# A change to a kernel

A Trainium2 kernel in Tile for eight cores. Each change is traced through the code before it is run; then its result is given, and at the end why.

## The inputs

From the reference program:

~~~python
D_MODEL = 1024
BATCH = 1
SEQ = 512
DEPTH = 1
DEC_BATCH = 1
DEC_SEQ = 1024
PAST_LEN = 128
GRID_W = 64
D_CONV = 256
CONV_K = 31
D_POOL = 256
POOL_WINDOWS = (2, 4, 8, 16)
N_POOL_GROUPS = len(POOL_WINDOWS)
POOL_GROUP = D_POOL // N_POOL_GROUPS
D_SC = 256
SC_K = 3
N_HEADS = 4
HEAD_DIM = 64
D_ATT = N_HEADS * HEAD_DIM
WIN_ROWS = 8
WIN_COLS = 16
Q_BLOCK_COLS = 16
KEY_BLOCK_COLS = 32
N_BRANCH = 4
D_FF = 2816
FFN_K = 3
EPS = 1e-6
NEG_INF = -1e30
OFF_A = 0
OFF_B = OFF_A + 2 * D_CONV
OFF_C = OFF_B + D_POOL
OFF_D = OFF_C + 3 * D_SC
OFF_G = OFF_D + 3 * D_ATT
D_IN = OFF_G + N_BRANCH * D_MODEL
kernel_name = 'hybrid_gated_parallel_encoder'
_drawn_inputs = setup_float32
def setup_float32(seed: int = 0) -> dict:
    key = jax.random.key(0)
    ks = jax.random.split(key, 24)
    f32 = jnp.float32
    def nrm(k, shape, s):
        return jax.random.normal(k, shape, f32) * s
    L = DEPTH
    return {
        'x_prompt': nrm(ks[0], (BATCH, SEQ, D_MODEL), 1.0),
        'x_sample': nrm(ks[1], (DEC_BATCH, DEC_SEQ, D_MODEL), 1.0),
        'norm1_g': 1.0 + nrm(ks[2], (L, D_MODEL), 0.05),
        'w_in': nrm(ks[3], (L, D_MODEL, D_IN), D_MODEL ** -0.5),
        'b_gate': nrm(ks[4], (L, N_BRANCH, D_MODEL), 0.1),
        'conv_a_w': nrm(ks[5], (L, CONV_K, D_CONV), CONV_K ** -0.5),
        'conv_a_b': nrm(ks[6], (L, D_CONV), 0.02),
        'ln_a_g': 1.0 + nrm(ks[7], (L, D_CONV), 0.05),
        'ln_a_b': nrm(ks[8], (L, D_CONV), 0.02),
        'w_out_a': nrm(ks[9], (L, D_CONV, D_MODEL), D_CONV ** -0.5),
        'pool_w': nrm(ks[10], (L, N_POOL_GROUPS, POOL_GROUP, POOL_GROUP), POOL_GROUP ** -0.5),
        'pool_scale': 1.0 + nrm(ks[11], (L, D_POOL), 0.1),
        'w_out_b': nrm(ks[12], (L, D_POOL, D_MODEL), D_POOL ** -0.5),
        'sc_w': nrm(ks[13], (L, SC_K, D_SC), SC_K ** -0.5),
        'w_out_c': nrm(ks[14], (L, D_SC, D_MODEL), D_SC ** -0.5),
        'rpb': nrm(ks[15], (L, N_HEADS, 2 * WIN_ROWS - 1, 2 * WIN_COLS - 1), 0.1),
        'w_out_d': nrm(ks[16], (L, D_ATT, D_MODEL), D_ATT ** -0.5),
        'w_o': nrm(ks[17], (L, D_MODEL, D_MODEL), D_MODEL ** -0.5),
        'norm2_g': 1.0 + nrm(ks[18], (L, D_MODEL), 0.05),
        'w_up': nrm(ks[19], (L, D_MODEL, 2 * D_FF), D_MODEL ** -0.5),
        'ffn_conv_w': nrm(ks[20], (L, FFN_K, 2 * D_FF), FFN_K ** -0.5),
        'w_down': nrm(ks[21], (L, D_FF, D_MODEL), D_FF ** -0.5),
        'final_g': 1.0 + nrm(ks[22], (D_MODEL,), 0.05),
    }
def setup_float32(seed=0):
    import zlib
    import numpy as np
    out = dict(_drawn_inputs(seed))
    spreads = {}
    factors = {'conv_a_b': 5.028, 'ln_a_g': 3.304, 'ln_a_b': 8.0, 'rpb': 8.0}
    for name, (base, spread) in spreads.items():
        noise = np.random.default_rng([zlib.crc32(name.encode()), seed]).standard_normal(out[name].shape)
        drawn = base * np.exp(spread * noise) if base else spread * noise
        out[name] = jnp.asarray(drawn.astype(out[name].dtype))
    for name, factor in factors.items():
        out[name] = (out[name] * factor).astype(out[name].dtype)
    return out
def setup_inputs():
    return {k: jnp.asarray(v).astype(jnp.bfloat16) for k, v in setup_float32(0).items()}
~~~

## The kernel

This version passes the check below. Parts that the changes do not touch are left out, as marked.

~~~python
import numpy as np
import ml_dtypes
from contextlib import ExitStack
import concourse.bass as bass
from concourse import mybir
from concourse.libnrt import PhysicalAddress, get_dma_mask_from_physical, logical_to_physical_core_id
BF = mybir.dt.bfloat16
F32 = mybir.dt.float32
AF = mybir.ActivationFunctionType
ALU = mybir.AluOpType
ET = mybir.EngineType
NEG = -1e30
NB = 13
def input_shard_spec():
    return {}
def _consts():
    bf = ml_dtypes.bfloat16
    c = {}
    c["ident"] = np.eye(128).astype(bf)
    eb = np.zeros((8, 128, 128), np.float32)
    for r in range(8):
        c0 = min(max(64 * r - 15, 0), 418)
# ... lines 23 to 34 left out
    kc = np.arange(64)
    ok = (kc[None] >= cs[:, None]) & (kc[None] < cs[:, None] + 16)
    mk = np.full((8, 2, 64, 18, 64), NEG, np.float32)
    for r in range(8):
# ... lines 39 to 71 left out
def _to_rank0(arm):
    base = arm.logical - arm.logical % 8
    phys = [logical_to_physical_core_id(base + r, arm.node_id_4 & 1, trn_type="TRN2") for r in range(8)]
    masks = [get_dma_mask_from_physical(p, phys[0]) for p in phys]
    return arm.logical % 8, PhysicalAddress.from_phys(phys[0]), masks
def kernel(tc, ins, outs):
    nc = tc.nc
    V, S, P, T, Q = nc.vector, nc.scalar, nc.gpsimd, nc.tensor, nc.sync
    cd = {k: nc.inline_tensor(v, name="c_" + k) for k, v in _consts().items()}
    tab = [nc.dram_tensor("tab%d" % i, [4, 30, 64], BF) for i in range(2)]
    groups = [list(range(8))]
    def wb(v, lo_, hi_):
        return v.with_bounds(min_val=lo_, max_val=hi_)
    def mine(k):
        return cd[k][bass.ds(pid, 1), :, :].rearrange("o p f -> (o p) f")
    with ExitStack() as es:
        es.enter_context(tc.manual_schedule(engines={ET.PE, ET.Activation, ET.DVE, ET.Pool, ET.SP}))
        wp = es.enter_context(tc.tile_pool(name="w", bufs=NB))
        gp = es.enter_context(tc.tile_pool(name="g", bufs=1))
        mix = ExitStack()
        cp = mix.enter_context(tc.tile_pool(name="c", bufs=1))
        e1 = ExitStack()
        ep = e1.enter_context(tc.tile_pool(name="e1", bufs=1))
        tp = e1.enter_context(tc.tile_pool(name="t1", bufs=2))
        ps = es.enter_context(tc.tile_pool(name="ps", bufs=4, space=bass.MemoryType.PSUM))
        def mm():
            return ps.tile([128, 512], F32, name="mm", tag="mm", bufs=3)
        def gt():
            return ps.tile([128, 512], F32, name="gt", tag="gt", bufs=2)
        def tb():
            return ps.tile([128, 1024], BF, name="tb", tag="tb", bufs=1)
        def sp_():
            return ps.tile([128, 1024], F32, name="sp", tag="sp", bufs=1)
        xp, xs = ins["x_prompt"][0], ins["x_sample"][0]
        x_t2 = ep.tile([128, 1024], BF, name="x_t2")
        x_t1 = ep.tile([128, 1024], BF, name="x_t1")
        ident = gp.tile([128, 128], BF, name="ident")
        eb = cp.tile([128, 128], BF, name="eb")
        stg = ep.tile([128, 4, 128], BF, name="stg")
        eps = gp.tile([128, 1], F32, name="eps")
        V.memset(eps[:], 1e-6)
        ones = gp.tile([128, 128], BF, name="ones")
        V.memset(ones[:], 1.0)
        V.memset(x_t1[96:128, :], 0.0)
        V.memset(stg[:], 0.0)
        scr = gp.tile([128, 1], F32, name="scr")
        def table(f):
            S.activation(scr[:], eps[:], f)
        table(AF.Sqrt)
        Q.dma_start(out=ident[:], in_=cd["ident"][:])
        pid = nc.partition_id()
        lo = pid >= 1
        hi = pid >= 7
        S.dma_start(out=x_t2[:], in_=xs[bass.ds(pid * 128, 128), :])
        c0 = wb(pid * 64 - lo * 15 - hi * 15, 0, 418)
        Q.dma_start(out=x_t1[0:94, :], in_=xp[bass.ds(c0, 94), :])
        Q.dma_start(out=stg[0:8, 0, :], in_=ins["norm1_g"].rearrange("o (c p) -> (o c) p", p=128))
        P.dma_start(out=x_t1[94:109, :], in_=xs[bass.ds(wb(pid * 128 - lo * 15, 0, 881), 15), :])
        P.dma_start(out=x_t1[109:124, :], in_=xs[bass.ds(wb(pid * 128 + 128 - hi * 128, 0, 896), 15), :])
        S.dma_start(out=eb[:], in_=mine("eb"))
        P.dma_start(out=stg[0:62, 1, :], in_=ins["conv_a_w"][0].rearrange("k (c p) -> (k c) p", p=128))
        for r0, r1, nme in ((62, 64, "conv_a_b"), (70, 72, "ln_a_g"), (72, 74, "ln_a_b"), (74, 76, "pool_scale"), (76, 84, "norm2_g")):
            P.dma_start(out=stg[r0:r1, 1, :], in_=ins[nme].rearrange("o (c p) -> (o c) p", p=128))
        P.dma_start(out=stg[64:70, 1, :], in_=ins["sc_w"][0].rearrange("k (c p) -> (k c) p", p=128))
        P.dma_start(out=stg[84:116, 1, :], in_=ins["b_gate"][0].rearrange("o (c p) -> (o c) p", p=128))
        P.dma_start(out=stg[116:124, 1, :], in_=ins["final_g"].rearrange("(c p) -> c p", p=128))
        P.dma_start(out=stg[0:88, 2, :], in_=ins["ffn_conv_w"][0][0:2].rearrange("k (c p) -> (k c) p", p=128))
        P.dma_start(out=stg[0:44, 3, :], in_=ins["ffn_conv_w"][0][2:3].rearrange("k (c p) -> (k c) p", p=128))
        wu_ = gt()
        for i in range(46):
            T.matmul(wu_[:, 0:128], ones[:], ones[:], start=True, stop=True)
        kv = ep.tile([128, 768], BF, name="kv")
        kva = cp.tile([128, 8, 768], BF, name="kva")
        ccs = ExitStack()
        cc = ccs.enter_context(tc.collective(replica_groups=groups, shared_outs=[kva[:]], sems=1))
        w_in = ins["w_in"][0].rearrange("(k p) m -> p k m", p=128)
        sent = []
        def wload(out, in_, kb):
            d = Q.dma_start(out=out, in_=in_)
            tot = 0
            for prev, n in reversed(sent):
                tot += n
                if tot > 1100:
                    tc.add_manual_dep(d.ins, prev.ins.name,
                                      mybir.DependencyInfo(mybir.DependencyClass.Sync, mybir.DependencyReason.DATA),
                                      reason="bounded weight queue")
                    break
            sent.append((d, kb))
        def wtile():
            return wp.tile([128, 4096], BF, name="w", tag="w")
        def load_in(c0_, n=512, parts=2):
            t = wtile()
            v = t[:, 0:8 * n].rearrange("p (k m) -> p k m", k=8)
            h = n // parts
            for i in range(parts):
                wload(v[:, :, i * h:(i + 1) * h], w_in[:, :, c0_ + i * h:c0_ + (i + 1) * h], 2 * h)
            return v
# ... lines 169 to 171 left out
        rp = ep.tile([21, 4, 64], BF, name="rp")
        V.memset(rp[:], 0.0)
        Q.dma_start(out=rp[3:18, :, 0:31], in_=ins["rpb"][0].rearrange("h r d -> r h d"))
        ic = ep.tile([128, 2, 192], F32, name="ic")
        Q.dma_start(out=ic[:].rearrange("p a b -> p (a b)"), in_=mine("ic"))
        W_c = load_in(768, parts=2)
        mk = cp.tile([128, 1152], BF, name="mk")
        Q.dma_start(out=mk[:], in_=mine("mk"))
        pw = cp.tile([128, 2, 128], BF, name="pw")
        P.memset(pw[:], 0.0)
        qz = cp.tile([128, 4, 128], BF, name="qz")
        qb = cp.tile([128, 2, 128], BF, name="qb")
        P.memset(qz[:], 0.0)
        P.memset(qb[:], 0.0)
        for o in range(2):
            Q.dma_start(out=pw[o * 64:o * 64 + 64, :, o * 64:o * 64 + 64],
                        in_=ins["pool_w"][0][o::2].rearrange("g c e -> c g e"))
        W_xq = load_in(1280, parts=2)
        dgt = [ep.tile([128, 31 * 128], BF, name="dgt%d" % i) for i in range(2)]
        P0 = wb((pid >= 3) + (pid >= 4) + (pid >= 5), 0, 3)
        i_s = wb(P0 * 2 - pid * 2 + 8, 0, 8)
        W_g = {}
        W_out = {}
        def load_out(*pair):
            t = wtile()
            v = t[:].rearrange("p (b k m) -> p b k m", b=2, k=2)
            for i, b in enumerate(pair):
                wload(v[:, i], ins["w_out_" + b][0].rearrange("(k p) m -> p k m", p=128), 512)
                W_out[b] = v[:, i]
        for bi in (2, 1, 0, 3):
# ... lines 202 to 204 left out
            if bi == 1:
                load_out("a", "d")
                sel = gp.tile([32, 4], BF, name="sel")
                Q.dma_start(out=sel[:], in_=mine("sel"))
                fg = gp.tile([128, 1024], BF, name="fg")
                Q.dma_start(out=fg[:], in_=ins["final_g"][:].unsqueeze(0).to_broadcast([128, 1024]))
        W_o = []
        for i in range(2):
# ... lines 213 to 228 left out
        for i in range(6):
            n = 4 if i < 5 else 2
            t = wtile()
            v = t[:, 0:n * 1024].rearrange("p (k m) -> p k m", k=n)
            for j in range(0, n, 2):
                wload(v[:, j:j + 2], wd[:, i * 4 + j:i * 4 + j + 2, :], 512)
            W_dn.append(v)
        hx = cp.tile([128, 8, 252], BF, name="hx")
        hT = cp.tile([128, 8, 192], BF, name="hT")
        xT = gp.tile([128, 8, 192], BF, name="xT")
        er = gp.tile([32, 1024], BF, name="er")
        par0 = gp.tile([128, 8], F32, name="par0")
        pt0 = tb()
        T.transpose(pt0[:, 0:8], stg[0:8, 0, :], ident[0:8, 0:8])
        V.tensor_copy(par0[:], pt0[:, 0:8])
        ssq = [tp.tile([128, 2], F32, name="ssq%d" % i, bufs=1) for i in range(2)]
        std = [tp.tile([128, 1], F32, name="std%d" % i, bufs=1) for i in range(2)]
        hn = [tp.tile([128, 1024], BF, name="hn%d" % i, bufs=1) for i in range(2)]
        junk = [tp.tile([128, 512], BF, name="junk%d" % i, bufs=1) for i in range(2)]
        xx = (x_t2, x_t1)
        for i in range(2):
            S.activation(junk[0][:], xx[i][:, 0:512], AF.Square, accum_out=ssq[i][:, 0:1])
            V.tensor_tensor_reduce(junk[1][:], xx[i][:, 512:1024], xx[i][:, 512:1024], 1.0 / 1024, 1e-6, ALU.mult, ALU.add,
                                   ssq[i][:, 1:2])
            S.activation(std[i][:], ssq[i][:, 0:1], AF.Sqrt, scale=1.0 / 1024, bias=ssq[i][:, 1:2])
        for i in range(2):
            V.reciprocal(std[i][:], std[i][:])
            V.tensor_scalar(hn[i][:], xx[i][:], std[i][:], None, ALU.mult)
        def gb_(k0, k1, n):
            return par0[:, k0:k1].unsqueeze(2).to_broadcast([128, k1 - k0, n])
        phA = tb()
        for k in range(8):
            T.transpose(phA[:, k * 128:(k + 1) * 128], hn[0][:, k * 128:(k + 1) * 128], ident[:])
        phv = phA[:].rearrange("p (k t) -> p k t", k=8)
        phB = [gt(), gt()]
        for k in range(8):
            T.matmul(phB[k // 4][:, (k % 4) * 128:(k % 4 + 1) * 128], hn[1][:, k * 128:(k + 1) * 128], eb[:], start=True, stop=True)
        pbv = [p[:].rearrange("p (k t) -> p k t", k=4) for p in phB]
        V.tensor_tensor(hT[:, 0:4, 64:192], phv[:, 0:4], gb_(0, 4, 128), ALU.mult)
        for k in range(4, 8):
            S.activation(hT[:, k, 64:192], phv[:, k], AF.Copy, scale=par0[:, k:k + 1])
        table(AF.Exp)
        KH = (slice(0, 4), slice(4, 8))
        for i in range(2):
            V.tensor_tensor(hT[:, KH[i], 0:64], pbv[i][:, :, 15:79], gb_(4 * i, 4 * i + 4, 64), ALU.mult)
        V.tensor_copy(hx[:, :, 109:237], hT[:, :, 64:192])
        for i in range(2):
            V.tensor_tensor(hx[:, KH[i], 0:109], pbv[i][:, :, 0:109], gb_(4 * i, 4 * i + 4, 109), ALU.mult)
            V.tensor_tensor(hx[:, KH[i], 237:252], pbv[i][:, :, 109:124], gb_(4 * i, 4 * i + 4, 15), ALU.mult)
        P.dma_start(out=tab[0][:, bass.ds(wb(8 - i_s, 0, 8), 21), :].rearrange("h r d -> r h d"), in_=rp[:])
        P.dma_start(out=tab[1][:, bass.ds(wb(pid + 1, 1, 8), 21), :].rearrange("h r d -> r h d"), in_=rp[:])
        def proj(out, w, m0, rhs, n):
            for k in range(8):
                T.matmul(out[:, 0:n], w[:, k, m0:m0 + 128], rhs[:, k, 0:n], start=(k == 0), stop=(k == 7))
        for hp in range(2):
            p = mm()
            proj(p, W_kv, hp * 128, hT, 192)
            S.copy(kv[:, hp * 128:(hp + 1) * 128], p[:, 64:192])
            V.tensor_copy(kv[:, 512 + hp * 64:512 + (hp + 1) * 64], p[:, 0:64])
        p = mm()
        for dh in range(2):
            for k in range(8):
                T.matmul(p[dh * 64:dh * 64 + 64, 0:128], hT[:, k, 0:64], W_kv[:, k, 256 + dh * 128:384 + dh * 128],
                         start=(k == 0), stop=(k == 7))
        V.tensor_copy(kv[:, 640:768], p[:, 0:128])
        p = mm()
        for k in range(8):
            T.matmul(p[:, 0:256], hT[:, k, 64:192], W_kv[:, k, 256:512], start=(k == 0), stop=(k == 7))
        S.copy(kv[:, 256:512], p[:, 0:256])
        inc = cc.remote_dma_broadcast_einops(kva[:], kv[:], remote_sem=cc.sems[0], repeat="R p f -> S p R f")
        cc.wait_inc(cc.sems[0], inc, acquire=[kva[:]])
        ccs.close()
        cc = ccs.enter_context(tc.collective(replica_groups=groups, shared_outs=[er[:]], sems=1))
        prx = tb()
        for k in range(8):
            T.transpose(prx[:, k * 128:(k + 1) * 128], x_t2[:, k * 128:(k + 1) * 128], ident[:])
        prb = sp_()
        for k in range(8):
            T.matmul(prb[:, k * 64:k * 64 + 64], x_t1[:, k * 128:(k + 1) * 128], eb[:, 15:79], start=True, stop=True)
        par = gp.tile([128, 2, 128], F32, name="par")
        pst = gt()[:, 0:64].bitcast(BF)
        T.transpose(pst[:, 0:128], stg[:, 1, :], ident[:])
        V.tensor_copy(par[:, 0, :], pst[:, 0:128])
        pA = par[:, 0, :]
        cab, scw, psc = pA[:, 62:64], pA[:, 64:70], pA[:, 74:76]
        cah = cp.tile([128, 62], F32, name="cah")
        V.tensor_scalar(cah[:], pA[:, 0:62], 0.5, None, ALU.mult)
        bgh = cp.tile([128, 32], F32, name="bgh")
        V.tensor_scalar(bgh[:], pA[:, 84:116], 0.5, None, ALU.mult)
        lng2 = cp.tile([128, 4], F32, name="lng2")
        V.tensor_scalar(lng2[:], pA[:, 70:74], 0.5, None, ALU.mult)
        n2g = pA[:, 76:84]
        def diag(eng, a, b):
            for j in range(a, b):
                i, k = j // 31, j % 31
                d = dgt[i][:, k * 128:(k + 1) * 128]
                w = cah[:, k * 2 + i:k * 2 + i + 1]
                if eng is S:
                    S.activation(d, ident[:], AF.Copy, scale=w)
                else:
                    eng.tensor_scalar(d, ident[:], w, None, ALU.mult)
        bs = cp.tile([128, 4, 640], BF, name="bs")
        bp = cp.tile([128, 2, 512], BF, name="bp")
        for a in range(2):
            P.dma_start(out=bs[a * 64:a * 64 + 64],
                        in_=bass.AP(tab[0], (10 - a) * 64 - 48, [[1, 64], [30 * 64, 4], [1, 640]]))
        for hh in range(2):
            P.dma_start(out=bp[hh * 64:hh * 64 + 64],
                        in_=bass.AP(tab[1], hh * 30 * 64 + 11 * 64 - 48, [[1, 64], [2 * 30 * 64, 2], [1, 512]]))
        S.copy(xT[:, :, 64:192], prx[:].rearrange("p (k t) -> p k t", k=8))
        S.copy(xT[:, :, 0:64], prb[:, 0:512].rearrange("p (k t) -> p k t", k=8))
        diag(V, 0, 8)
        aext = ep.tile([128, 2, 252], BF, name="aext")
        for i in range(2):
            pg = mm()
            proj(pg, W_a, 256 + i * 128, hx, 252)
            th = tp.tile([128, 252], BF, name="tha")
            S.activation(th[:], pg[:, 0:252], AF.Tanh, scale=0.5)
            diag(S, 8 + 12 * i, 12 + 12 * i)
            pv = mm()
            proj(pv, W_a, i * 128, hx, 252)
            V.scalar_tensor_tensor(aext[:, i, :], th[:], 1.0, pv[:, 0:252], ALU.add, ALU.mult)
            diag(V, 12 + 12 * i, 20 + 11 * i)
        xb = ep.tile([128, 2, 252], F32, name="xb")
        for i in range(2):
            p = mm()
            proj(p, W_b, i * 128, hx, 252)
            S.copy(xb[:, i, :], p[:, 0:252])
            diag(S, 37 + 4 * i, 41 + 4 * i)
        s2 = ep.tile([128, 2, 252], F32, name="s2")
        s4 = ep.tile([128, 2, 252], F32, name="s4")
        pb = cp.tile([128, 2, 192], BF, name="pb")
        P.tensor_add(s2[:, :, 1:252], xb[:, :, 0:251], xb[:, :, 1:252])
        P.tensor_add(s4[64:128, 0, 2:251], s2[64:128, 0, 1:250], s2[64:128, 0, 3:252])
        P.tensor_add(s4[:, 1, 2:251], s2[:, 1, 1:250], s2[:, 1, 3:252])
        P.tensor_copy(s4[0:64, 0, 2:251], s2[0:64, 0, 2:251])
        P.tensor_add(s2[:, 1, 4:249], s4[:, 1, 2:247], s4[:, 1, 6:251])
        P.tensor_add(s4[64:128, 1, 8:245], s2[64:128, 1, 4:241], s2[64:128, 1, 12:249])
        P.tensor_copy(s4[0:64, 1, 8:245], s2[0:64, 1, 8:245])
        for dst, src, n in ((0, 15, 64), (64, 109, 128)):
            P.tensor_mul(s2[:, :, src:src + n], s4[:, :, src:src + n], ic[:, :, dst:dst + n])
            P.tensor_sub(pb[:, :, dst:dst + n], s2[:, :, src:src + n], xb[:, :, src:src + n])
        act = {b: cp.tile([128, 2, 192], BF, name="act_" + b) for b in "abcd"}
        pc = ep.tile([128, 2, 252], F32, name="pc")
        cc3 = ep.tile([128, 2, 222], F32, name="cc3")
        p3s = []
        for i in range(2):
            p1 = mm()
            proj(p1, W_c, 256 + i * 128, hx, 252)
            gs = tp.tile([128, 252], F32, name="gs")
            S.copy(gs[:], p1[:, 0:252])
            diag(S, 49 + 9 * i, 53 + 9 * i)
            p3 = gt()
            proj(p3, W_c, i * 128, hT, 192)
            p3s.append(p3)
            p2 = mm()
            proj(p2, W_xq, i * 128, hx, 252)
            V.tensor_tensor(pc[:, i, :], p2[:, 0:252], gs[:], ALU.mult)
            S.mul(cc3[:, i, :], pc[:, i, 14:236], scw[:, i:i + 1])
            diag(V, 45 + 8 * i, 49 + 9 * i)
            V.scalar_tensor_tensor(cc3[:, i, :], pc[:, i, 15:237], scw[:, 2 + i:3 + i], cc3[:, i, :], ALU.mult, ALU.add)
            V.scalar_tensor_tensor(cc3[:, i, :], pc[:, i, 16:238], scw[:, 4 + i:5 + i], cc3[:, i, :], ALU.mult, ALU.add)
            V.tensor_tensor(act["c"][:, i, 0:64], p3[:, 0:64], cc3[:, i, 0:64], ALU.mult)
            V.tensor_tensor(act["c"][:, i, 64:192], p3[:, 64:192], cc3[:, i, 94:222], ALU.mult)
        diag(V, 31, 37)
        for hp in range(2):
            p = mm()
            proj(p, W_xq, 256 + hp * 128, hT, 192)
            for hh in range(2):
                r = slice(hh * 64, hh * 64 + 64)
                S.mul(qz[r, hp * 2 + hh, :].rearrange("p (a t) -> p a t", a=2),
                      p[r, 64:192].rearrange("p (a t) -> p a t", a=2)[:, :, ::-1], 0.125)
                S.mul(qb[r, hp, hh * 64:hh * 64 + 64], p[r, 0:64][:, ::-1], 0.125)
        ca = cp.tile([128, 2, 192], F32, name="ca")
        cab16 = cp.tile([128, 2, 192], BF, name="cab16")
        for i in range(2):
            p = mm()
            for off, n, dst in ((0, 64, 0), (94, 128, 64)):
                for j in range(31):
                    T.matmul(p[:, dst:dst + n], dgt[i][:, j * 128:(j + 1) * 128], aext[:, i, off + j:off + j + n],
                             start=(j == 0), stop=(j == 30))
            S.activation(ca[:, i, :], p[:, 0:192], AF.Identity, bias=cab[:, i:i + 1])
            V.tensor_copy(cab16[:, i, :], ca[:, i, :])
        pst = tb()
        for i in range(2):
            T.transpose(pst[:, i * 128:(i + 1) * 128], stg[:, 2 + i, :], ident[:])
        fpar = gp.tile([128, 2, 128], F32, name="fpar")
        V.tensor_copy(fpar[:], pst[:, 0:256].rearrange("p (a b) -> p a b", a=2))
# ... lines 417 to 419 left out
        ep = e2.enter_context(tc.tile_pool(name="e2", bufs=1, reuse_waits="tile"))
        tp = e2.enter_context(tc.tile_pool(name="t2", bufs=2, reuse_waits="tile"))
        tg = {}
        mg = ep.tile([128, 8, 192], F32, name="mg")
        merged = gp.tile([128, 8, 192], BF, name="merged")
        names = "abcd"
        kw = ep.tile([128, 5, 512], BF, name="kw")
        vp = ep.tile([128, 4, 256], BF, name="vp")
        st = {}
        def gate(bi, m):
            p = gt()
            proj(p, W_g[bi][m // 4], (m % 4) * 128, hT, 192)
            t = ep.tile([128, 192], BF, name="tg%d" % bi, tag="tg%d" % (bi % 2), bufs=10)
            S.activation(t[:], p[:, 0:192], AF.Tanh, scale=0.5, bias=bgh[:, bi * 8 + m:bi * 8 + m + 1])
            tg[bi, m] = t
        def br(bi, m):
            p = mm()
            b = names[bi]
            for k in range(2):
                T.matmul(p[:, 0:192], W_out[b][:, k, m * 128:(m + 1) * 128], act[b][:, k, :], start=(k == 0), stop=(k == 1))
            if bi == 2:
                V.scalar_tensor_tensor(mg[:, m, :], tg[bi, m][:], 1.0, p[:, 0:192], ALU.add, ALU.mult)
                return
            t = tp.tile([128, 192], F32, name="term", bufs=4)
            V.scalar_tensor_tensor(t[:], tg[bi, m][:], 1.0, p[:, 0:192], ALU.add, ALU.mult)
            if bi == 3:
                V.tensor_add(merged[:, m, :], mg[:, m, :], t[:])
            else:
                P.tensor_add(mg[:, m, :], mg[:, m, :], t[:])
        def ln1():
            pm = mm()
            for i in range(2):
                T.matmul(pm[:, 0:192], ones[:], cab16[:, i, :], start=(i == 0), stop=(i == 1))
            mean = tp.tile([128, 192], F32, name="mean")
            S.mul(mean[:], pm[:, 0:192], 1.0 / 256)
            sq = ep.tile([128, 2, 192], BF, name="sqa")
            V.tensor_tensor(ca[:], ca[:], mean[:].unsqueeze(1).to_broadcast([128, 2, 192]), ALU.subtract)
            S.activation(sq[:], ca[:], AF.Square)
            st["sq"] = sq
        def ln2():
            pm = mm()
            for i in range(2):
                T.matmul(pm[:, 0:192], ones[:], st["sq"][:, i, :], start=(i == 0), stop=(i == 1))
            sd = tp.tile([128, 192], F32, name="sda")
            S.activation(sd[:], pm[:, 0:192], AF.Sqrt, scale=1.0 / 256, bias=eps[:])
            table(AF.Exp)
            st["sd"] = sd
        def ln2b():
            sd = st["sd"]
            V.reciprocal(sd[:], sd[:])
            V.tensor_tensor(ca[:], ca[:], sd[:].unsqueeze(1).to_broadcast([128, 2, 192]), ALU.mult)
            for i in range(2):
                P.tensor_scalar(ca[:, i, :], ca[:, i, :], lng2[:, i:i + 1], lng2[:, 2 + i:3 + i], ALU.mult, ALU.add)
        def ln3():
            th = tp.tile([128, 2, 192], F32, name="thl")
            S.activation(th[:], ca[:], AF.Tanh)
            V.scalar_tensor_tensor(act["a"][:], th[:], 1.0, ca[:], ALU.add, ALU.mult)
        def brb():
            for i in range(2):
                p = mm()
                T.matmul(p[:, 0:192], pw[:, i, :], pb[:, i, :], start=True, stop=True)
                S.mul(act["b"][:, i, :], p[:, 0:192], psc[:, i:i + 1])
        def att_in():
            V.tensor_copy(kw[:, :, 0:256], kva[:, bass.ds(P0, 5), 0:256])
            V.tensor_copy(kw[:, :, 256:512], kva[:, bass.ds(P0, 5), 256:512])
            for dh in range(2):
                for od in range(2):
                    P.dma_start(out=vp[od * 64:od * 64 + 64, :, dh * 128:(dh + 1) * 128],
                                in_=kva[dh * 64:dh * 64 + 64, od::2, 640:768])
        def att_B(u):
            if u < 4:
                P.tensor_tensor(bs[:, u], bs[:, u], mk[:, 0:640], ALU.add)
            else:
                P.tensor_tensor(bp[:, u - 4], bp[:, u - 4], mk[:, 640:1152], ALU.add)
        def att_S(u):
            sp = sp_()
            if u < 4:
                hp = u // 2
                n = 640
                T.matmul(sp[:, 0:512], qz[:, u, :], kw[:, 0:4, hp * 128:(hp + 1) * 128], start=True, stop=True)
                T.matmul(sp[:, 512:640], qz[:, u, :], kw[:, 4, hp * 128:(hp + 1) * 128], start=True, stop=True)
                bias = bs[:, u]
            else:
                hp = u - 4
                n = 512
                T.matmul(sp[:, 0:512], qb[:, hp, :], kva[:, :, 512 + hp * 64:576 + hp * 64], start=True, stop=True)
                bias = bp[:, hp]
            so = tp.tile([128, 640], F32, name="so")
            mx = tp.tile([128, 1], F32, name="mx")
            V.tensor_tensor_reduce(so[:, 0:n], sp[:, 0:n], bias, -1.0, 1e30, ALU.add, ALU.min, mx[:])
            st["so", u] = so, mx, n
        def att_E(u):
            so, mx, n = st["so", u]
            pe = tp.tile([128, 640], BF, name="pe")
            sm = tp.tile([128, 1], F32, name="sm")
            S.activation(pe[:, 0:n], so[:, 0:n], AF.Exp, scale=-1.0, bias=mx[:], accum_out=sm[:])
            V.reciprocal(sm[:], sm[:])
            V.tensor_scalar(pe[:, 0:n], pe[:, 0:n], sm[:], None, ALU.mult)
            st["pe", u] = pe, n
        def att_T(u):
            pe, n = st["pe", u]
            pt = tb()
            for c in range(n // 128):
                T.transpose(pt[:, c * 128:(c + 1) * 128], pe[:, c * 128:(c + 1) * 128], ident[:])
            pT = tp.tile([128, 640], BF, name="pT")
            S.copy(pT[:, 0:n], pt[:, 0:n])
            st["pT", u] = pT
        def att_O(u):
            pT = st["pT", u]
            po = mm()
            if u < 4:
                hp, hh = u // 2, u % 2
# ... lines 532 to 535 left out
                V.tensor_copy(act["d"][r, hp, 64:192].rearrange("p (a t) -> p a t", a=2),
                              po[r, 0:128].rearrange("p (a t) -> p a t", a=2)[:, :, ::-1])
            else:
                hp = u - 4
                for c in range(4):
# ... lines 541 to 545 left out
        ev = {}
        def at(s, f, *a):
            ev.setdefault(s, []).append((f, a))
        at(0, brb)
        at(0, att_in)
        at(6, ln1)
        at(8, ln2)
        at(10, ln2b)
        at(14, ln3)
        for u in range(6):
            at(0, att_B, u)
            q = (3, 5, 8, 11, 13, 16)[u]
            at(q, att_S, u)
            at(q + 1, att_E, u)
            at(q + 3, att_T, u)
            at(q + 5, att_O, u)
        for m in range(8):
            at(8 + m, br, 2, m)
            at(16 + m, br, 1, m)
            at(18 + m, br, 0, m)
            at(25 + m, br, 3, m)
        slots = [(bi, m) for bi in (2, 1, 0, 3) for m in range(8)]
        for s in range(33):
# ... lines 569 to 573 left out
        cp = es.enter_context(tc.tile_pool(name="c2", bufs=1, reuse_waits="tile"))
        tp = es.enter_context(tc.tile_pool(name="t2", bufs=2, reuse_waits="tile"))
        x1 = cp.tile([128, 8, 192], F32, name="x1")
        x1b = cp.tile([128, 8, 128], BF, name="x1b")
        xg = cp.tile([128, 8, 196], BF, name="xg")
        h2 = cp.tile([128, 8, 196], BF, name="h2")
        table(AF.Sqrt)
        EC = (0, 63, 64, 191)
        med = cp.tile([128, 8, 4], BF, name="med")
        xed = cp.tile([128, 8, 4], BF, name="xed")
# ... lines 584 to 586 left out
        sq2 = cp.tile([128, 8, 192], BF, name="sq2")
        def wo_mm(p, m, k0, k1):
            for k in range(k0, k1):
                T.matmul(p[:, 0:192], W_o[m // 4][:, k, (m % 4) * 128:(m % 4) * 128 + 128], merged[:, k, :],
                         start=(k == 0), stop=(k == 7))
        def wo_out(p, m):
            V.scalar_tensor_tensor(x1[:, m, :], p[:, 0:192], 0.5, xT[:, m, :], ALU.mult, ALU.add)
            S.activation(sq2[:, m, :], x1[:, m, :], AF.Square)
            S.activation(xg[:, m, 67:195], x1[:, m, 64:192], AF.Copy, scale=n2g[:, m:m + 1])
            V.tensor_scalar(xg[:, m, 1:65], x1[:, m, 0:64], n2g[:, m:m + 1], None, ALU.mult)
            P.tensor_copy(x1b[:, m, :], x1[:, m, 64:192])
        pw = [gt(), gt(), mm()]
        for m in range(3):
            wo_mm(pw[m], m, 0, 6)
        wo_mm(pw[0], 0, 6, 7)
        wo_mm(pw[1], 1, 6, 7)
        wo_mm(pw[0], 0, 7, 8)
        pE = mm()
        for m in range(8):
            for k in range(8):
                T.matmul(pE[:, m * 4:m * 4 + 4], W_o[m // 4][:, k, (m % 4) * 128:(m % 4) * 128 + 128], med[:, k, :],
                         start=(k == 0), stop=(k == 7))
        ed = cp.tile([128, 8, 4], BF, name="ed")
        V.scalar_tensor_tensor(ed[:].rearrange("p a b -> p (a b)"), pE[:, 0:32], 0.5,
                               xed[:].rearrange("p a b -> p (a b)"), ALU.mult, ALU.add)
        wo_mm(pw[1], 1, 7, 8)
        wo_mm(pw[2], 2, 6, 8)
        pe4 = tb()
        for k in range(8):
            T.transpose(pe4[0:4, k * 128:(k + 1) * 128], ed[:, k, :], ident[:])
        es4 = cp.tile([4, 1024], BF, name="es4")
        V.tensor_copy(es4[:], pe4[0:4, :])
        inc = cc.remote_dma_broadcast_einops(er[:], es4[:], remote_sem=cc.sems[0], repeat="R e f -> S (R e) f")
        cc.wait_inc(cc.sems[0], inc, acquire=[er[:]])
# ... lines 621 to 623 left out
        for m in range(3, 8):
            p = mm()
            wo_mm(p, m, 0, 8)
            wo_out(p, m)
        phh = tb()[:, 0:64].bitcast(F32)
        for k in range(8):
            T.matmul(phh[:, k * 4:(k + 1) * 4], er[:, k * 128:(k + 1) * 128], sel[:], start=True, stop=True)
        phv = phh[:, 0:32].rearrange("p (k e) -> p k e", k=8)
        sqh = cp.tile([128, 8, 4], BF, name="sqh")
        S.activation(sqh[:], phv, AF.Square)
        HS = (slice(0, 67, 66), slice(65, 196, 130))
        for e in range(2):
            V.tensor_tensor(xg[:, :, HS[e]], phv[:, :, 2 * e:2 * e + 2],
                            n2g.unsqueeze(2).to_broadcast([128, 8, 2]), ALU.mult)
        pm = gt()
        for m in range(8):
            T.matmul(pm[:, 0:192], ones[:], sq2[:, m, :], start=(m == 0), stop=(m == 7))
        for k in range(8):
            T.matmul(pm[:, 192:196], ones[:], sqh[:, k, :], start=(k == 0), stop=(k == 7))
        r2 = cp.tile([128, 196], F32, name="r2")
        sc2 = dict(scale=1.0 / 1024, bias=eps[:])
        S.activation(r2[:, 67:195], pm[:, 64:192], AF.Sqrt, **sc2)
        S.activation(r2[:, 1:65], pm[:, 0:64], AF.Sqrt, **sc2)
        for e in range(2):
            S.activation(r2[:, HS[e]], pm[:, 192 + 2 * e:194 + 2 * e], AF.Sqrt, **sc2)
        table(AF.Silu)
        V.reciprocal(r2[:], r2[:])
        g = cp.tile([128, 22, 194], BF, name="g")
        oa = [cp.tile([n, 7, 512], BF, name="oa%d%d" % (n, i)) for n in (128, 64) for i in range(2)]
        for t in oa:
            n = t.shape[0]
            Q.dma_start(out=t[:], in_=cd["zero"][:].unsqueeze(1).to_broadcast([n, 7, 512]))
        def descale(p):
            uc = tp.tile([128, 196], F32, name="uc", bufs=4)
            V.tensor_tensor(uc[:], p[:, 0:196], r2[:], ALU.mult)
            return uc
        def conv3(p, m, raw):
            o = tp.tile([128, 194], BF, name="t1", bufs=4)
            t0 = tp.tile([128, 194], F32, name="t0", bufs=4)
            S.mul(t0[:], p[:, 0:194], fw[0][:, m:m + 1])
            if m < 22:
                t2 = tp.tile([128, 194], F32, name="t2_", bufs=3)
                S.mul(t2[:], p[:, 1:195], fw[1][:, m:m + 1])
                V.scalar_tensor_tensor(t0[:], p[:, 2:196], fw[2][:, m:m + 1], t0[:], ALU.mult, ALU.add)
                P.tensor_add(o[:], t0[:], t2[:])
            else:
                V.scalar_tensor_tensor(t0[:], p[:, 1:195], fw[1][:, m:m + 1], t0[:], ALU.mult, ALU.add)
                V.scalar_tensor_tensor(o[:], p[:, 2:196], fw[2][:, m:m + 1], t0[:], ALU.mult, ALU.add)
            return o
        pend = []
        def fin(m, ug, uv):
            sg = tp.tile([128, 194], BF, name="sg", bufs=3)
            S.activation(sg[:], ug[:], AF.Silu)
            P.tensor_mul(g[:, m, :], sg[:], uv[:])
        nt = [0]
        def bank():
            nt[0] += 1
            return gt() if nt[0] % 5 < 2 else mm()
        def up(m, gate, rhs):
            p = bank()
            proj(p, W_up[m // 2][:, gate], (m % 2) * 128, rhs, 196)
            return p
        NR = 2
        raws = [(m, up(m, 1, xg), up(m, 0, xg)) for m in range(NR)]
        for k in range(8):
            if k < 5:
                V.tensor_tensor(h2[:, k, :], xg[:, k, :], r2[:], ALU.mult)
            else:
                P.tensor_tensor(h2[:, k, :], xg[:, k, :], r2[:], ALU.mult)
        raws = [(m, descale(a), descale(b)) for m, a, b in raws]
        for m, a, b in raws:
            pend.append((m, conv3(a, 22 + m, True), conv3(b, m, True)))
        co = None
        for m in range(NR, 22):
            ug = conv3(up(m, 1, h2), 22 + m, False)
            uv = conv3(up(m, 0, h2), m, False)
            pend.append((m, ug, uv))
            while len(pend) > 1:
                fin(*pend.pop(0))
        fin(*pend.pop(0))
        table(AF.Sqrt)
        co = es.enter_context(tc.collective(replica_groups=groups, shared_outs=[t[:] for t in oa], sems=4))
        co.wait_entry_barrier(synchronizes=[t[:] for t in oa])
        def gather(slot, o, dst, n, f):
            Q.dma_start(out=dst[0:n, f:f + 512], in_=o[:])
            for arm in tc.SwitchCoreId([ET.Pool], n=128):
                r, to, masks = _to_rank0(arm)
                if r == 0:
                    co.wait_inc(co.sems[slot], sum(bin(m).count("1") for m in masks[1:]), acquire=[oa[slot][:]])
                else:
                    co.remote_dma(oa[slot][:, r - 1, :], o[:], remote_sem=co.sems[slot], pid=to.pnc, routing_id=to.rid,
                                  dma_engine_mask=masks[r])
            Q.dma_start(out=dst[n:8 * n, f:f + 512].rearrange("(r t) f -> t r f", t=n), in_=oa[slot][:])
# ... lines 717 to 720 left out
        def dnt(f, k0, k1):
            for k in range(k0, k1):
                T.matmul(po[f][:], g[:, k, 66:194], W_dn[k // 4][:, k % 4, f * 512:(f + 1) * 512],
                         start=False, stop=(k == 21))
        jk = tp.tile([128, 1024], BF, name="jk", bufs=1)
        ss = tp.tile([128, 2], F32, name="ss", bufs=1)
# ... lines 727 to 732 left out
        sd = tp.tile([128, 1], F32, name="sd", bufs=1)
# ... lines 734 to 736 left out
        o = [tp.tile([128, 512], BF, name="os%d" % i, bufs=1) for i in range(2)]
# ... lines 738 to 742 left out
        yT = tp.tile([128, 8, 64], BF, name="yT", bufs=1)
        yg = tp.tile([128, 8, 64], BF, name="yg", bufs=1)
        sqy = tp.tile([128, 8, 64], BF, name="sqy", bufs=1)
        pt = tb()
        pss = sp_()
        def dn_t(m):
            T.matmul(pss[0:64, 0:1], sqy[:, m, :], ones[:, 0:1], start=(m == 0), stop=(m == 7))
            T.transpose(pt[0:64, m * 128:(m + 1) * 128], yg[:, m, :], ident[:])
# ... lines 751 to 762 left out
        sd = tp.tile([64, 1], F32, name="sdp", bufs=1)
        S.activation(sd[:], pss[0:64, 0:1], AF.Sqrt, scale=1.0 / 1024, bias=eps[0:64, :])
        V.reciprocal(sd[:], sd[:])
        o = [tp.tile([64, 512], BF, name="op%d" % i, bufs=1) for i in range(2)]
# ... lines 767 to 771 left out
~~~

## The check

Each version is built for the chip and then run in the instruction-level simulator with its race detector on. The run must end, and the outputs must be finite and agree with the reference within bounds. A version can fail by a data race, a semaphore race, a deadlock, NaN or inf, wrong values, a read of memory that it has not written, or a refusal by the build. The simulator fills memory that was never written with NaN and refuses most reads of bytes that still belong to an earlier tile. Tile gives a tile its slot at its first write; tiles of one tag take their slots in the order in which the code first writes them, while other ready work may be reordered; a deadlock over slots is found when the kernel is built.

## Change 1, to the kernel above

~~~diff
--- before.py
+++ after.py
@@ -114,6 +114,8 @@
         V.memset(ones[:], 1.0)
         V.memset(x_t1[96:128, :], 0.0)
         V.memset(stg[:], 0.0)
+        onef = gp.tile([96, 128], F32, name="onef")
+        P.memset(onef[:], 1.0)
         scr = gp.tile([128, 1], F32, name="scr")
         def table(f):
             S.activation(scr[:], eps[:], f)
@@ -138,7 +140,7 @@
         P.dma_start(out=stg[0:88, 2, :], in_=ins["ffn_conv_w"][0][0:2].rearrange("k (c p) -> (k c) p", p=128))
         P.dma_start(out=stg[0:44, 3, :], in_=ins["ffn_conv_w"][0][2:3].rearrange("k (c p) -> (k c) p", p=128))
         wu_ = gt()
-        for i in range(46):
+        for i in range(56):
             T.matmul(wu_[:, 0:128], ones[:], ones[:], start=True, stop=True)
         kv = ep.tile([128, 768], BF, name="kv")
         kva = cp.tile([128, 8, 768], BF, name="kva")
@@ -187,7 +189,8 @@
             Q.dma_start(out=pw[o * 64:o * 64 + 64, :, o * 64:o * 64 + 64],
                         in_=ins["pool_w"][0][o::2].rearrange("g c e -> c g e"))
         W_xq = load_in(1280, parts=2)
-        dgt = [ep.tile([128, 31 * 128], BF, name="dgt%d" % i) for i in range(2)]
+        NPT = 17
+        dgt = [ep.tile([128, NPT * 128], BF, name="dgt%d" % i) for i in range(2)]
         P0 = wb((pid >= 3) + (pid >= 4) + (pid >= 5), 0, 3)
         i_s = wb(P0 * 2 - pid * 2 + 8, 0, 8)
         W_g = {}
@@ -238,9 +241,6 @@
         xT = gp.tile([128, 8, 192], BF, name="xT")
         er = gp.tile([32, 1024], BF, name="er")
         par0 = gp.tile([128, 8], F32, name="par0")
-        pt0 = tb()
-        T.transpose(pt0[:, 0:8], stg[0:8, 0, :], ident[0:8, 0:8])
-        V.tensor_copy(par0[:], pt0[:, 0:8])
         ssq = [tp.tile([128, 2], F32, name="ssq%d" % i, bufs=1) for i in range(2)]
         std = [tp.tile([128, 1], F32, name="std%d" % i, bufs=1) for i in range(2)]
         hn = [tp.tile([128, 1024], BF, name="hn%d" % i, bufs=1) for i in range(2)]
@@ -260,6 +260,9 @@
         for k in range(8):
             T.transpose(phA[:, k * 128:(k + 1) * 128], hn[0][:, k * 128:(k + 1) * 128], ident[:])
         phv = phA[:].rearrange("p (k t) -> p k t", k=8)
+        pt0 = sp_()[:, 0:4].bitcast(BF)
+        T.transpose(pt0[:, 0:8], stg[0:8, 0, :], ident[0:8, 0:8])
+        V.tensor_copy(par0[:], pt0[:, 0:8])
         phB = [gt(), gt()]
         for k in range(8):
             T.matmul(phB[k // 4][:, (k % 4) * 128:(k % 4 + 1) * 128], hn[1][:, k * 128:(k + 1) * 128], eb[:], start=True, stop=True)
@@ -320,7 +323,7 @@
         n2g = pA[:, 76:84]
         def diag(eng, a, b):
             for j in range(a, b):
-                i, k = j // 31, j % 31
+                i, k = j // NPT, j % NPT
                 d = dgt[i][:, k * 128:(k + 1) * 128]
                 w = cah[:, k * 2 + i:k * 2 + i + 1]
                 if eng is S:
@@ -337,24 +340,35 @@
                         in_=bass.AP(tab[1], hh * 30 * 64 + 11 * 64 - 48, [[1, 64], [2 * 30 * 64, 2], [1, 512]]))
         S.copy(xT[:, :, 64:192], prx[:].rearrange("p (k t) -> p k t", k=8))
         S.copy(xT[:, :, 0:64], prb[:, 0:512].rearrange("p (k t) -> p k t", k=8))
-        diag(V, 0, 8)
+        diag(V, 0, 10)
         aext = ep.tile([128, 2, 252], BF, name="aext")
+        acc = ep.tile([128, 2, 222], F32, name="acc")
+        dve_taps = [(i, k) for i in range(2) for k in range(NPT, 31)]
+        def taps(n):
+            for _ in range(n):
+                i, k = dve_taps.pop(0)
+                a, w = aext[:, i, k:k + 222], cah[:, k * 2 + i:k * 2 + i + 1]
+                if k == NPT:
+                    V.tensor_scalar(acc[:, i, :], a, w, cab[:, i:i + 1], ALU.mult, ALU.add)
+                else:
+                    V.scalar_tensor_tensor(acc[:, i, :], a, w, acc[:, i, :], ALU.mult, ALU.add)
         for i in range(2):
             pg = mm()
             proj(pg, W_a, 256 + i * 128, hx, 252)
             th = tp.tile([128, 252], BF, name="tha")
             S.activation(th[:], pg[:, 0:252], AF.Tanh, scale=0.5)
-            diag(S, 8 + 12 * i, 12 + 12 * i)
+            diag(S, 10 + 4 * i, 14 + 4 * i)
             pv = mm()
             proj(pv, W_a, i * 128, hx, 252)
             V.scalar_tensor_tensor(aext[:, i, :], th[:], 1.0, pv[:, 0:252], ALU.add, ALU.mult)
-            diag(V, 12 + 12 * i, 20 + 11 * i)
+            taps(5)
         xb = ep.tile([128, 2, 252], F32, name="xb")
         for i in range(2):
             p = mm()
             proj(p, W_b, i * 128, hx, 252)
             S.copy(xb[:, i, :], p[:, 0:252])
-            diag(S, 37 + 4 * i, 41 + 4 * i)
+            diag(S, 18 + 4 * i, 22 + 4 * i)
+            taps(3)
         s2 = ep.tile([128, 2, 252], F32, name="s2")
         s4 = ep.tile([128, 2, 252], F32, name="s4")
         pb = cp.tile([128, 2, 192], BF, name="pb")
@@ -369,28 +383,29 @@
             P.tensor_mul(s2[:, :, src:src + n], s4[:, :, src:src + n], ic[:, :, dst:dst + n])
             P.tensor_sub(pb[:, :, dst:dst + n], s2[:, :, src:src + n], xb[:, :, src:src + n])
         act = {b: cp.tile([128, 2, 192], BF, name="act_" + b) for b in "abcd"}
-        pc = ep.tile([128, 2, 252], F32, name="pc")
+        pc = ep.tile([128, 2, 224], F32, name="pc")
+        hc = hx[:, :, 14:238]
         cc3 = ep.tile([128, 2, 222], F32, name="cc3")
         p3s = []
         for i in range(2):
             p1 = mm()
-            proj(p1, W_c, 256 + i * 128, hx, 252)
-            gs = tp.tile([128, 252], F32, name="gs")
-            S.copy(gs[:], p1[:, 0:252])
-            diag(S, 49 + 9 * i, 53 + 9 * i)
+            proj(p1, W_c, 256 + i * 128, hc, 224)
+            gs = tp.tile([128, 224], F32, name="gs")
+            S.copy(gs[:], p1[:, 0:224])
+            diag(S, 26 + 4 * i, 30 + 4 * i)
             p3 = gt()
             proj(p3, W_c, i * 128, hT, 192)
             p3s.append(p3)
             p2 = mm()
-            proj(p2, W_xq, i * 128, hx, 252)
-            V.tensor_tensor(pc[:, i, :], p2[:, 0:252], gs[:], ALU.mult)
-            S.mul(cc3[:, i, :], pc[:, i, 14:236], scw[:, i:i + 1])
-            diag(V, 45 + 8 * i, 49 + 9 * i)
-            V.scalar_tensor_tensor(cc3[:, i, :], pc[:, i, 15:237], scw[:, 2 + i:3 + i], cc3[:, i, :], ALU.mult, ALU.add)
-            V.scalar_tensor_tensor(cc3[:, i, :], pc[:, i, 16:238], scw[:, 4 + i:5 + i], cc3[:, i, :], ALU.mult, ALU.add)
+            proj(p2, W_xq, i * 128, hc, 224)
+            V.tensor_tensor(pc[:, i, :], p2[:, 0:224], gs[:], ALU.mult)
+            S.mul(cc3[:, i, :], pc[:, i, 0:222], scw[:, i:i + 1])
+            taps(4)
+            V.scalar_tensor_tensor(cc3[:, i, :], pc[:, i, 1:223], scw[:, 2 + i:3 + i], cc3[:, i, :], ALU.mult, ALU.add)
+            V.scalar_tensor_tensor(cc3[:, i, :], pc[:, i, 2:224], scw[:, 4 + i:5 + i], cc3[:, i, :], ALU.mult, ALU.add)
             V.tensor_tensor(act["c"][:, i, 0:64], p3[:, 0:64], cc3[:, i, 0:64], ALU.mult)
             V.tensor_tensor(act["c"][:, i, 64:192], p3[:, 64:192], cc3[:, i, 94:222], ALU.mult)
-        diag(V, 31, 37)
+        taps(4)
         for hp in range(2):
             p = mm()
             proj(p, W_xq, 256 + hp * 128, hT, 192)
@@ -404,10 +419,11 @@
         for i in range(2):
             p = mm()
             for off, n, dst in ((0, 64, 0), (94, 128, 64)):
-                for j in range(31):
+                for j in range(NPT):
                     T.matmul(p[:, dst:dst + n], dgt[i][:, j * 128:(j + 1) * 128], aext[:, i, off + j:off + j + n],
-                             start=(j == 0), stop=(j == 30))
-            S.activation(ca[:, i, :], p[:, 0:192], AF.Identity, bias=cab[:, i:i + 1])
+                             start=(j == 0), stop=(j == NPT - 1))
+            for off, n, dst in ((0, 64, 0), (94, 128, 64)):
+                V.tensor_tensor(ca[:, i, dst:dst + n], p[:, dst:dst + n], acc[:, i, off:off + n], ALU.add)
             V.tensor_copy(cab16[:, i, :], ca[:, i, :])
         pst = tb()
         for i in range(2):
@@ -458,16 +474,22 @@
             st["sq"] = sq
         def ln2():
             pm = mm()
-            for i in range(2):
-                T.matmul(pm[:, 0:192], ones[:], st["sq"][:, i, :], start=(i == 0), stop=(i == 1))
-            sd = tp.tile([128, 192], F32, name="sda")
-            S.activation(sd[:], pm[:, 0:192], AF.Sqrt, scale=1.0 / 256, bias=eps[:])
-            table(AF.Exp)
-            st["sd"] = sd
+            for c in range(2):
+                for i in range(2):
+                    T.matmul(pm[0:96, c:c + 1], st["sq"][:, i, c * 96:c * 96 + 96], ones[:, 0:1], start=(i == 0), stop=(i == 1))
+            rv = tp.tile([96, 2], F32, name="rv", bufs=1)
+            V.tensor_scalar(rv[:], pm[0:96, 0:2], 1.0 / 256, 1e-6, ALU.mult, ALU.add)
+            P.tensor_scalar(rv[:], rv[:], -0.5, None, ALU.pow)
+            st["rv"] = rv
+        def ln2a():
+            rd = tp.tile([96, 2, 96], F32, name="rd", bufs=1)
+            for c in range(2):
+                V.tensor_scalar(rd[:, c, :], ident[0:96, 0:96], st["rv"][:, c:c + 1], None, ALU.mult)
+            st["rd"] = rd
         def ln2b():
-            sd = st["sd"]
-            V.reciprocal(sd[:], sd[:])
-            V.tensor_tensor(ca[:], ca[:], sd[:].unsqueeze(1).to_broadcast([128, 2, 192]), ALU.mult)
+            pm = mm()
+            T.matmul(pm[:, 0:192], onef[:], st["rd"][:].rearrange("p c t -> p (c t)"), start=True, stop=True)
+            V.tensor_tensor(ca[:], ca[:], pm[:, 0:192].unsqueeze(1).to_broadcast([128, 2, 192]), ALU.mult)
             for i in range(2):
                 P.tensor_scalar(ca[:, i, :], ca[:, i, :], lng2[:, i:i + 1], lng2[:, 2 + i:3 + i], ALU.mult, ALU.add)
         def ln3():
@@ -549,9 +571,10 @@
         at(0, brb)
         at(0, att_in)
         at(6, ln1)
-        at(8, ln2)
-        at(10, ln2b)
-        at(14, ln3)
+        at(7, ln2)
+        at(8, ln2a)
+        at(9, ln2b)
+        at(12, ln3)
         for u in range(6):
             at(0, att_B, u)
             q = (3, 5, 8, 11, 13, 16)[u]
~~~

### Trace

1. Hunks in order.
- `onef`: new `gp` tile [96,128] F32, filled by `P.memset`.
- Warm-up loop: 56 matmuls into `wu_` instead of 46.
- `dgt`: 17 blocks instead of 31 per tile.
- `pt0`: moves from tag `tb` to the first `sp` tile, issued after `phA`.
- `diag`: index modulus becomes 17.
- `acc` and `taps`: new, DVE convolution for taps 17 to 30. The diag ranges are redrawn.
- `pc`, `gs`: 224 columns, fed through the view `hc`.
- Conv matmul loop: 17 taps. `ca` now comes from PSUM plus `acc`.
- `ln2`, `ln2a`, `ln2b`: reciprocal square root in token-on-partition layout, Pool `pow`, fp32 matmul broadcast.
- Event slots: ln2, ln2a, ln2b, ln3 at 7, 8, 9, 12.

2. `onef`: 128·4 = 512 bytes per partition, held to the end. `P.memset(onef[:], 1.0)` covers all 96 partitions that `ln2b` reads, long before it. Space: in the e1 phase `dgt` frees 2·14·128·2 = 7168 bytes against 1776 for `acc`. In the e2 phase the new `rd` (768) and `rv` replace two `sda` buffers (1536). The last phase grows by only 512. No space question follows.

3. Warm-up: each matmul writes `wu_[:, 0:128]` with `start=True` and nothing reads it. Ten more repeats change only time.

4. `pt0 = sp_()[:, 0:4].bitcast(BF)`: four fp32 columns are eight bf16 columns, and `stg[0:8, 0, :]` transposes to [128,8]. Types agree, the count is even and the start is aligned, which the Trainium skill's PSUM page asks of 2-byte transposes. Is `par0` read before it is written? Its first readers are the `hT` operations with `gb_(0, 4, 128)` and `scale=par0[:, k:k+1]`, all after `V.tensor_copy(par0[:], pt0[:, 0:8])`.

5. Does the new `sp` tile jam the tag, which has one slot? The next user is `prb`, after the key/value projections. `pt0` has one reader, that V copy, which waits only on the transpose; the transpose waits on `stg` and `ident`, both DMA and memset work. PE meets `phA` first, which needs `hn[0]`, which does not need `par0`. No circle. Tag `tb` loses a tile, so `phA` takes its slot first and `prx` follows after `phA`'s readers.

6. Diag coverage: V takes 0–9; S takes 10–13 and 14–17, then 18–21 and 22–25, then 26–29 and 30–33. That is 34 = 2·17 blocks, each once. Index 16 gives i=0, k=16; 17 gives i=1, k=0; 33 gives i=1, k=16. Every block the conv loop reads (`j` 0 to 16) is written earlier in the code, so none is unwritten.

7. Taps: 5+5, 3+3, 4+4, 4 = 28 = 2·14, so `dve_taps` ends empty. First call, i=0: k 17–21; the second takes 22–26. Then 27–29, then k=30 of i=0 with k=17, 18 of i=1. Is `aext[:, 1, :]` written by then? Its `scalar_tensor_tensor` sits in the second trip of the earlier loop, and the cross-instruction dependency is Tile's to track. The last k reads columns 30:252 of 252, in bounds.

8. Does `acc` exist before it is accumulated into? k=17 is the first tap for each i and takes the `if k == NPT` arm, writing all 222 columns with `cab` added. Both pointer scalars, `w` and `cab[:, i:i + 1]`, are fp32, meeting the VectorE rule that two must share a dtype. Later taps use one scalar, a bf16 and an fp32 SBUF input, both at partition 0, so no quadrant difference.

9. Values of the split: the matmul gives the sum over j<17 of w_j·aext[off+j+t]; `acc[off+t]` gives the sum over k≥17 of w_k·aext[k+off+t] plus bias. `acc[:, i, off:off + n]` with (0,64) and (94,128) ends at 222 exactly. The halved `cah` applies to both halves, and the bias enters once, since the Identity activation is gone. `ca` is written over 0:64 and 64:192, in full.

10. PSUM in that loop: the group for columns 0:64 closes before the second group's `start` clears the bank's bits, and data stays. Nothing is accumulated into the first group afterwards. Each add takes one PSUM and one SBUF input, legal on VectorE.

11. `hc` is `hx[:, :, 14:238]`, 224 columns. Old slices of `pc` at 14:236, 15:237, 16:238 become 0:222, 1:223, 2:224. `gs` and both projections are 224 wide. `act["c"]` still reads `cc3` at 0:64 and 94:222. Consistent.

12. `ln2`: stationary `st["sq"][:, i, c*96:c*96+96]` is 128×96, moving `ones[:, 0:1]`; column c of partitions 0–95 gets the channel sum for token 96c+p. Group c=0 finishes before c=1 starts, and start clears only bits. `rv` = sum/256 + 1e-6, all [96,2] written by V, then raised to −0.5 in SBUF by Pool; the value is positive, so no NaN. Is `ALU.pow` legal on Pool? The operands are SBUF fp32, so PSUM is not involved; the Trainium skill does not say which ALU operations Pool takes. This remains the least covered point.

13. `ln2a`: `ident[0:96, 0:96]` times `rv[:, c]` gives a diagonal, both halves of `rd` written. `ln2b`: `onef` (K=96, M=128) with 192 fp32 columns gives, on every partition, rv of token 96c+t. Both operands are fp32 and 768 bytes fit one bank. The multiply reads one PSUM operand. The result equals the former reciprocal of the square root.

14. Order: `st["sq"]` is set in slot 6, `rv` in 7, `rd` in 8, the product in 9, `ln3` in 12, and `br(0, ·)` from 18. Could V↔Pool waits circle? Pool's `pow` stands behind `att_B`, the pooling work and `vp` DMAs; none needs a later V result. Each `pm` in tag `mm` is freed by a V operation of the same function. The removed `table(AF.Exp)` only restored the set that Sqrt had displaced, and both are gone together. The driver of the slots and att_O are left out, and no verdict rests on them.

15. Weighing: indices, coverage, slot order and values all close. The riskiest new access is the `acc` accumulation, closed by the `if k == NPT` write; Pool `pow` is the residual doubt about the build. The forecast is a pass.

Verdict before the run: it passes the check (chance of passing: 82 in 100).

### Result

The version was refused by the build.

~~~text
AssertionError: tensor_scalar on nc.gpsimd: op0=pow and op1=bypass must each be one of bypass, add, subtract, mult, max, min, is_equal, is_gt, is_ge, is_le, is_lt, the Pool engine's TENSOR_SCALAR op set (neuron-cc: NCC_IXCG966 "Instruction engine check failed (Pool)"; a bit-vector op pair is a Vector-engine-only form there, NCC_IBIR766). not_equal and the bit-vector ops run on nc.vector.tensor_scalar; divide, pow, mod and abs_max on neither engine's tensor_scalar
~~~

## Trying a fix

Step 12 left the `pow` on Pool as its open doubt, and the message settles it: `tensor_scalar` on `nc.gpsimd` takes no `op0=pow`, nor does the Vector form. `P.tensor_scalar(rv[:], rv[:], -0.5, None, ALU.pow)` needs a Sqrt activation and a V reciprocal instead.

~~~diff
--- before.py
+++ after.py
@@ -480,5 +480,7 @@
             rv = tp.tile([96, 2], F32, name="rv", bufs=1)
             V.tensor_scalar(rv[:], pm[0:96, 0:2], 1.0 / 256, 1e-6, ALU.mult, ALU.add)
-            P.tensor_scalar(rv[:], rv[:], -0.5, None, ALU.pow)
+            S.activation(rv[:], rv[:], AF.Sqrt)
+            table(AF.Exp)
+            V.reciprocal(rv[:], rv[:])
             st["rv"] = rv
         def ln2a():
~~~

`rv` still holds sum/256 + 1e-6, so the square root and reciprocal give the intended value on [96, 2], in forms that the kernel already uses. `table(AF.Exp)` returns as before the change. The new S and V waits form no circle, because `ln2a` and `ln2b` come later, and no tile is added. The remaining risk is a fault that the early refusal hid, such as the fp32 matmul on `onef` or the space total. Chance of passing: 86 in 100.

The patched version passed the check.

The run confirms that `pow` was the fault the build met and that the hunks pass together, though not on a chip; no run tested one alone. The patch cures it but gives up the root off the Scalar engine and brings back `table(AF.Exp)`. "Needs" is too strong: the message rules out `tensor_scalar` alone. Sqrt could also read `pm[0:96, 0:2]` directly, with `scale=1.0 / 256` and `bias=eps[0:96, :]`.

## Why change 1 failed

The set of operations belongs to the instruction form and the engine, so legal memory, shape and dtype do not admit an operation. The rule comes from the build's assertion. Before the change, `ln2` took the root with `AF.Sqrt` and `ln2b` inverted it with `V.reciprocal`, while the `P.tensor_scalar` there used `mult` and `add`.

On a chip. The build refuses this version, so no program exists and nothing reaches a chip.

The trace in hindsight. Step 12 went wrong. It asked "Is `ALU.pow` legal on Pool?", noted that PSUM was not involved, and left the point open as "the least covered point". Step 15 kept it as "the residual doubt about the build" and still forecast a pass. Memory access was checked; membership of the operation in that instruction's set was left open.

The printed code gave a warning but no proof: its other `P.tensor_scalar` uses `ALU.mult, ALU.add`, and its roots go through `AF.Sqrt`, so no printed line vouched for `pow` in a `tensor_scalar`. The set itself had to be known.

Step 14 has a small slip: "Each `pm` in tag `mm` is freed by a V operation of the same function" fails for `ln1`, where `S.mul(mean[:], pm[:, 0:192], 1.0 / 256)` reads it. No circle follows, and the patched version passed. The recounts in steps 6 and 7 (34 blocks, 28 taps) hold.

To carry over. When a change puts an ALU operation into `tensor_scalar`, check it against the set that this form takes on the chosen engine; `pow` is in neither Pool's nor Vector's. Legal memory and dtype do not settle it. A value that one instruction form refuses to compute may be had from others, as from a Sqrt activation and `V.reciprocal` here.
